# A change to a kernel

A Trainium2 kernel in raw Bass. Each change is traced through the code before it is run; then its result is given, and at the end why.

## The inputs

From the reference program:

~~~python
D_MODEL = 1024
BATCH = 1
SEQ = 256
DEPTH = 2
DEC_BATCH = 8
DEC_SEQ = 4
PAST_LEN = 2048
PAGE_SIZE = 128
N_MIXERS = 2
N_A_LAYERS = (DEPTH + 1) // 2
N_B_LAYERS = DEPTH // 2
D_RNN = D_MODEL
N_RG_BLOCKS = 16
RG_BLOCK = D_RNN // N_RG_BLOCKS
RG_CONV_W = 4
RG_C = 8.0
D_CONV = D_MODEL
CONF_CONV_W = 31
N_KEYS = 128
N_EXPERTS = N_KEYS * N_KEYS
N_RHEADS = 8
D_KEY = 256
D_HALF = D_KEY // 2
TOPK = 16
EXPERT_BLOCK = 128
EPS = 1e-6
kernel_name = 'hawk_conformer_peer_hybrid_step'
~~~

The reference program's inputs, by name, type and shape:

~~~text
x_prompt: float32 [1, 256, 1024]
x_sample: float32 [8, 4, 1024]
state_rglru_h: float32 [1, 8, 1024]
state_rglru_conv: float32 [1, 8, 3, 1024]
state_conformer_conv: float32 [1, 8, 30, 1024]
norm_mix: float32 [2, 1024]
norm_ffn: float32 [2, 1024]
norm_final: float32 [1024]
rg_w_in: float32 [1, 1024, 2048]
rg_conv_w: float32 [1, 4, 1024]
rg_conv_b: float32 [1, 1024]
rg_w_a: float32 [1, 16, 64, 64]
rg_b_a: float32 [1, 1024]
rg_w_i: float32 [1, 16, 64, 64]
rg_b_i: float32 [1, 1024]
rg_lambda: float32 [1, 1024]
rg_w_out: float32 [1, 1024, 1024]
cf_w_pw1: float32 [1, 1024, 2048]
cf_b_pw1: float32 [1, 2048]
cf_dw_w: float32 [1, 31, 1024]
cf_dw_b: float32 [1, 1024]
cf_ln_g: float32 [1, 1024]
cf_ln_b: float32 [1, 1024]
cf_w_pw2: float32 [1, 1024, 1024]
cf_b_pw2: float32 [1, 1024]
peer_w_q: float32 [2, 1024, 2048]
peer_sub_keys: float32 [2, 8, 2, 128, 128]
peer_u: float32 [2, 16384, 1024]
peer_v: float32 [2, 16384, 1024]
~~~

## The kernel

This version passes the check below. Parts that the changes do not touch are left out, as marked.

~~~python
from contextlib import ExitStack
import concourse.bass as bass
from concourse import mybir
ALU = mybir.AluOpType
ACT = mybir.ActivationFunctionType
AX_X = mybir.AxisListType.X
F32 = mybir.dt.float32
F32R = mybir.dt.float32r
BF16 = mybir.dt.bfloat16
U32 = mybir.dt.uint32
P = 128
D = 1024
CH = D // P
TP = 256
NSEQ, SL = 8, 4
TS = NSEQ * SL
T = TP + TS
RG_W, CF_W = 4, 31
SIDE_TAPS = 18
HEADS, KEYS, TOPK = 8, 128, 16
GROUPS = 2 * HEADS
PICKS = HEADS * TOPK
EPS = 1e-6
RG_C = 8.0
LOWEST = -3.0e38
DEPTH = 2
SLOTS = 4
LEAD = 3
HT = 64
HS = 36
BLOCKS = ((0, HS), (HS, HT), (HT, HT + HS), (HT + HS, 2 * HT))
IN0, IN_N = 0, 16
OUT0, OUT_N = 16, 8
Q0, Q_N = 24, 16
UA0 = 40
STREAM_V = ((104, 1), (136, 3), (232, 1), (264, 1))
# ... lines 37 to 51 left out
LAYER = layer_slabs()
SLABS = len(LAYER)
TOTAL = DEPTH * SLABS
PASSES = 5
PASS_HALF = (0, 1, 0, 1, 0)
PASS_ENDS = [max(r for r, s in enumerate(LAYER) if s[0] == "V" and s[3] == p) for p in range(PASSES)]
PASS_STARTS = [min(r for r, s in enumerate(LAYER) if s[0] == "V" and s[3] == p) for p in range(PASSES)]
V_AT = [r for r, s in enumerate(LAYER) if s[0] == "V"]
V_INDEX = {r: i for i, r in enumerate(V_AT)}
U_INDEX = {r: i for i, r in enumerate(r for r, s in enumerate(LAYER) if s[0] == "U")}
PAIRS = len(V_INDEX)
POOL_END = 46
GTOK = (12, 16, 12, 16)
GCH = [T // t for t in GTOK]
GATE0 = [sum(GCH[:b]) for b in range(4)]
GATES = sum(GCH)
ROUTED = 76
def gate_schedule():
    at = []
    for b in range(4):
        kind = [(s[0], s[2] // HT * 2 + (s[2] % HT >= HS)) if s[0] in "UV" else None for s in LAYER]
        made = max(r for r, k in enumerate(kind) if k == ("U", b))
        first = ROUTED if b == 0 else made + 1
        last = min(r for r, k in enumerate(kind) if k == ("V", b)) - 4
        if b == 1:
            first = min(r for r, k in enumerate(kind) if k == ("V", 0))
        room = [1.5 if LAYER[r][0] == "V" else 2.3 for r in range(first, last + 1)]
        total, done, r = sum(room), 0.0, first - 1
        for c in range(GCH[b]):
            while done <= total * c / GCH[b] and r < last:
                r += 1
                done += room[r - first]
            at.append(r)
    return at
ONEHOTS_AT = gate_schedule()
USE_IN, USE_Q, USE_U, USES = 0, 8, 16, 80
X_OUT, X_ALL = 8, 8 + 4 * PASSES
SUM_MIX, SUM_FFN, SUM_MEAN, SUM_VAR, SUM_FINAL = (0, 2), (1, 5), 3, 4, 6
SQ_ACT = {0: 1, 1: 9, 2: 13, 4: 14, 5: 22, 6: 26}
SQ_DVE = {0: 1, 2: 2, 4: 3, 6: 4}
SRC_MIX, SRC_LRU, SRC_FFN = (0, 3 * CH), CH, (2 * CH, 4 * CH + 3)
SRC_CONV, SRC_CENTRED, SRC_SCALED, SRC_FINAL = 4 * CH + 1, 4 * CH + 2, 4 * CH + 3, 5 * CH + 3
PUB_MIX, PUB_OUT, PUB_FFN = (0, 3), (1, 4), (2, 5)
CF_STORES = 1 + CH
TERMS = 3
SCORED = 9
TURN_AT = (72, 74)
EXP_AT = (54, 67, 73)
PICKS_AT = (73, 75)
# ... lines 101 to 107 left out
NCOL = _n
EXT = TP + RG_W - 1 + NSEQ * (SL + RG_W - 1)
EXT_S = TP + RG_W - 1
ZEXT = TP + CF_W - 1 + NSEQ * (SL + CF_W - 1)
ZEXT_S = TP + CF_W - 1
ZROW = SL + CF_W - 1
def build(nc, x0, stream, cols_d, keys_d, blocks_d, cstate_d, y_d, h_d, rgc_d, cfp_d, cfs_d):
    with ExitStack() as ctx:
        def sb(name, shape, dt=F32):
            return ctx.enter_context(nc.sbuf_tensor(name, shape, dt))
        def sem(name):
            return ctx.enter_context(nc.semaphore(name))
        x = sb("x", [P, CH, T])
        act_hi = sb("act_hi", [P, CH, T], F32R)
# ... lines 122 to 133 left out
        ones = sb("ones", [P, P])
        rstd = sb("rstd", [P, T])
# ... lines 136 to 139 left out
        h_last = sb("h_last", [P, CH, 1 + NSEQ])
        rg_last = sb("rg_last", [P, CH, 1 + NSEQ, RG_W - 1])
        flat = hidden[:, :, :].rearrange("p a t -> p (a t)")
        def view(base, lo, *dims):
            n = 1
            for d in dims:
                n *= d
            v = base[:, lo:lo + n]
            names = "abcd"[:len(dims)]
            if len(dims) > 1:
                v = v.rearrange(f"p ({' '.join(names)}) -> p {' '.join(names)}",
                                **dict(zip(names, dims)))
            return v
        CT = CH * T
# ... lines 154 to 160 left out
        z_ext = view(flat, 0, CH, ZEXT)
        cv = view(flat, CH * ZEXT, CH, T)
        sq_cf = view(flat, CH * ZEXT + CT, CH, T)
        glu_gate = view(flat, CH * ZEXT + 2 * CT, 2, T)
        mean = view(flat, CH * ZEXT + 2 * CT + 2 * T, T)
        Q_SLOT, TOP_SLOT, SCORE_SLOT = 16, 44, 48
        q_t = view(flat, Q_SLOT * T, GROUPS, T)
        TOPS = (2 * GROUPS + 4) * TOPK
# ... lines 169 to 172 left out
        A, B, C, E = 0, 2304, 4352, 6400
        work_f = work[:, :]
        work_b = work[:, :].bitcast(BF16)
        sq = view(work_f, A, CH, T)
        keys = view(work_f, B, GROUPS, KEYS)
        blocks = view(work_f, C, 2, CH, P)
        cstate = view(work_f, C, CH, NSEQ, CF_W - 1)
        conv_prod = view(work_f, E, NSEQ, SL, CF_W)
        diag = view(work_f, A, SIDE_TAPS, P)
        cv_odd = view(work_f, C, TP)
        cand = [view(work_f, A, h, TOPK * TOPK) for h in (HEADS, HEADS, 2)]
        best = [view(work_f, E, h, TOPK) for h in (HEADS, HEADS, 2)]
        pos = [view(work_f, E + 128, h, TOPK).bitcast(U32) for h in (HEADS, HEADS, 2)]
# ... lines 186 to 193 left out
        def onehot_views(b, buf):
            base, tok, n = 2 * (C, B)[buf], GTOK[b], BLOCKS[b][1] - BLOCKS[b][0]
            j = view(work_b, base, tok // 2, KEYS, 2)
            mask = view(work_b, base + tok * KEYS, tok // 2, n, 2)
            terms = [view(work_b, base + tok * (KEYS + (k + 1) * n), tok // 2, n, 2) for k in range(TERMS)]
            assert tok * (KEYS + (TERMS + 1) * n) <= 4096
            return j, mask, terms
        ps = ctx.enter_context(nc.psum_tensor("ps", [P, 8, 512], F32))
        LIN, NORM, GBANK, ACC = 0, 2, 2, 4
        SMP_BANK = 7
        def score_bank(u):
            return 2 + u % 5
        landed = [sem(f"landed_{k}") for k in range(SLOTS)]
        w_hi_ready = sem("w_hi_ready")
        lo_by_pool = sem("lo_by_pool")
        lo_by_dve = sem("lo_by_dve")
        slab_used = sem("slab_used")
        evacuated = [sem("evacuated_0"), sem("evacuated_1")]
        acc_done = sem("acc_done")
        loaded = sem("loaded")
        loaded_l = sem("loaded_l")
        consts_ready = sem("consts_ready")
        x_updated = sem("x_updated")
        sq_act = sem("sq_act")
        sq_dve = sem("sq_dve")
        summed = sem("summed")
        std_ready = sem("std_ready")
        src_ready = sem("src_ready")
        silu_ready = sem("silu_ready")
        act_hi_ready = sem("act_hi_ready")
# ... lines 224 to 244 left out
        step = sem("step")
        glu_ready = sem("glu_ready")
        diag_ready = sem("diag_ready")
        tap_added = sem("tap_added")
        taps_read = sem("taps_read")
        stored = sem("stored")
        states_ready = sem("states_ready")
        states_out = sem("states_out")
        block = ctx.enter_context(nc.Block())
        def pairs(v):
            return v.rearrange("p a (n two) -> p a n two", two=2)
        def per_token(v, shape):
            return v.rearrange("p (a two) -> p a two", two=2).unsqueeze(2).to_broadcast(shape)
        def of_token(v, t):
            return v[:, t // 2, :, t % 2]
        def col(name, c, n=1):
            return cols[:, COLS[name] + c:COLS[name] + c + n]
        def by_pool(n):
            return n % SLABS < POOL_END
        def lo_ready(n):
            L, r = n // SLABS, n % SLABS
            if by_pool(n):
                return lo_by_pool, POOL_END * L + r + 1
            return lo_by_dve, (SLABS - POOL_END) * L + r - POOL_END + 1
        def slots_of(r):
            e = LAYER[r][2] % HT
            return slice(e, e + (1 if LAYER[r][0] == "U" else 2))
        def block_of(r):
            e = LAYER[r][2]
            return 2 * (e // HT) + (e % HT >= HS)
        @block.sync
        def _(sp):
            sp.dma_start(x[:, :, :], x0).then_inc(loaded, 16)
            sp.dma_start(cols[:, :], cols_d).then_inc(loaded, 16)
            for n in range(TOTAL):
                if n >= SLOTS:
                    ready, count = lo_ready(n - SLOTS)
                    sp.wait_ge(ready, count)
                place = n // SLABS * SLABS + LAYER[n % SLABS][1]
                sp.dma_start(land[:, n % SLOTS, :], stream[place]).then_inc(landed[n % SLOTS], 16)
            for c in range(CH):
                sp.wait_ge(src_ready, SRC_FINAL + c + 1)
                sp.dma_start(y_d[:, c, :], sq[:, c, :]).then_inc(stored, 16)
            sp.wait_ge(stored, 16 * (CH + CF_STORES))
            sp.wait_ge(states_out, 32)
        @block.gpsimd
        def _(pool):
            nc.gpsimd.memset(ones[:, :], 1.0).then_inc(consts_ready, 1)
            nc.gpsimd.memset(ident[:, :], 0.0).then_inc(consts_ready, 1)
            nc.gpsimd.memset(blocks, 0.0).then_inc(consts_ready, 1)
            nc.gpsimd.iota(iota[:, :], pattern=[[1, KEYS]], base=0, channel_multiplier=0,
                           allow_small_or_imprecise_dtypes=True).then_inc(consts_ready, 1)
            pool.wait_ge(consts_ready, 4)
            nc.gpsimd.affine_select(out=ident[:, :], in_=ident[:, :], compare_op=ALU.not_equal,
                                    fill=1.0, base=0, pattern=[[-1, P]],
                                    channel_multiplier=1).then_inc(consts_ready, 1)
            for n in range(TOTAL):
                if by_pool(n):
                    k = n % SLOTS
                    pool.wait_ge(w_hi_ready, n + 1)
                    nc.gpsimd.tensor_tensor(w_lo[:, k, :], land[:, k, :], w_hi[:, k, :].bitcast(F32),
                                            ALU.subtract).then_inc(lo_by_pool, 1)
        @block.scalar
        def _(act):
            def tap_diagonals(c):
                for k in range(SIDE_TAPS):
                    if c:
                        act.wait_ge(tap_added, SIDE_TAPS * (c - 1) + k + 1)
                    nc.scalar.activation(diag[:, k, :], ident[:, :], ACT.Copy,
                                         scale=col("cf_dw_w", k * CH + c)).then_inc(diag_ready, 1)
            def split(n):
                if n >= TOTAL:
                    return
                m = n % SLOTS
                act.wait_ge(landed[m], 16 * (n // SLOTS) + 16)
                if n >= SLOTS:
                    act.wait_ge(slab_used, n - SLOTS + 1)
                nc.scalar.copy(w_hi[:, m, :], land[:, m, :]).then_inc(w_hi_ready, 1)
            def square(c, x_count):
                act.wait_ge(x_updated, x_count)
                nc.scalar.activation(sq[:, c, :], x[:, c, :], ACT.Square).then_inc(sq_act, 1)
            def root(n):
                act.wait_ge(summed, n + 1)
                nc.scalar.activation(rstd[:, :], ps[:, NORM, 0:T], ACT.Sqrt, bias=EPS,
                                     scale=1.0 / D).then_inc(std_ready, 1)
            def publish(ready, base):
                for c in range(CH):
                    act.wait_ge(ready, base + c + 1)
                    nc.scalar.copy(act_hi[:, c, :], sq[:, c, :]).then_inc(act_hi_ready, 1)
            def layer(L):
                base = L * SLABS
                use = L * USES
                def used(r):
                    act.wait_ge(slab_used, base + r + 1)
# ... lines 339 to 374 left out
                else:
                    for n in range(IN_N):
# ... lines 377 to 382 left out
                        if c >= 2:
                            act.wait_ge(evacuated[1], use + USE_IN + c - 1)
                        nc.scalar.activation(glu_gate[:, c % 2, :], ps[:, LIN, 0:T], ACT.Sigmoid,
                                             bias=col("cf_b_pw1", CH + c)).then_inc(evacuated[0], 1)
                    act.wait_ge(evacuated[1], use + USE_Q)
                    act.dma_start(cfp_d, z_ext[:, :, ZEXT_S - (CF_W - 1):ZEXT_S]).then_inc(stored, 16)
                    for c in range(CH):
                        act.dma_start(cfs_d[:, c], z_ext[:, c, ZEXT_S:ZEXT].rearrange(
                            "p (s w) -> p s w", s=NSEQ)[:, :, SL:]).then_inc(stored, 16)
                    act.wait_ge(summed, SUM_MEAN + 1)
                    nc.scalar.activation(mean, ps[:, NORM, 0:T], ACT.Copy,
                                         scale=1.0 / D).then_inc(std_ready, 1)
                    act.wait_ge(src_ready, SRC_CENTRED)
                    nc.scalar.activation(sq_cf[:, 0:4, :], cv[:, 0:4, :], ACT.Square).then_inc(sq_act, 1)
                    root(SUM_VAR)
                    act.wait_ge(src_ready, SRC_SCALED)
                    for c in range(CH):
                        nc.scalar.activation(sq[:, c, :], cv[:, c, :], ACT.Silu,
                                             bias=col("cf_ln_b", c),
                                             scale=col("cf_ln_g", c)).then_inc(silu_ready, 1)
                    publish(silu_ready, 0)
                for n in range(OUT_N):
                    split(base + OUT0 + n + LEAD)
                    if n:
                        square(n - 1, X_ALL * L + n)
                square(CH - 1, X_ALL * L + X_OUT)
                root(SUM_FFN[L])
                if L == 0:
                    act.wait_ge(states_ready, 3 + CH)
                    act.dma_start(h_d, h_last[:, :, :]).then_inc(states_out, 16)
                    act.dma_start(rgc_d, rg_last[:, :, :, :]).then_inc(states_out, 16)
                publish(src_ready, SRC_FFN[L])
                def scores_out(b):
                    for u in (2 * b, 2 * b + 1):
                        act.wait_ge(scored, SCORED * L + u + 1)
                        nc.scalar.copy(scores[u % 2][:, 4 * b:4 * b + 4, :].rearrange("p g k -> p (g k)"),
                                       ps[:, score_bank(u), :]).then_inc(scores_copied, 1)
                    if b == 3:
                        act.wait_ge(scored, SCORED * (L + 1))
                        nc.scalar.copy(scores[2].rearrange("p g k -> p (g k)"),
                                       ps[:, SMP_BANK, :]).then_inc(scores_copied, 1)
                for n in range(Q_N):
                    split(base + Q0 + n + LEAD)
                    if n % 4 == 1 and n > 1:
                        scores_out(n // 4 - 1)
                    used(Q0 + n)
                    nc.scalar.copy(q_t[:, n, :], ps[:, LIN + n % 2, 0:T]).then_inc(evacuated[n % 2], 1)
                if L == 1:
                    act.wait_ge(stored, 16 * CF_STORES)
                for r in range(UA0, SLABS):
                    kind = LAYER[r][0]
# ... lines 434 to 441 left out
                        nc.scalar.copy(g_hi[:, ring:ring + 2, :],
                                       hidden[:, slots_of(r + 1), :]).then_inc(g_hi_ready, 1)
                    split(base + r + LEAD)
                    if r == UA0 + 1:
                        scores_out(3)
                    for u in range(2):
                        if r == PICKS_AT[u]:
# ... lines 449 to 479 left out
            act.wait_ge(loaded, 32)
            nc.scalar.activation(sq[:, 0:4, :], x[:, 0:4, :], ACT.Square).then_inc(sq_act, 1)
            layer(0)
            act.dma_start(keys, keys_d[1]).then_inc(loaded_l, 16)
            act.dma_start(cstate, cstate_d).then_inc(loaded_l, 16)
            layer(1)
            for c in range(4):
                square(c, X_ALL * DEPTH - 3 + c)
            root(SUM_FINAL)
        @block.tensor
        def _(pe):
            def column_sum(n, src, waits):
                for s, v in waits:
                    pe.wait_ge(s, v)
                for c in range(CH):
                    mm = nc.tensor.matmul(ps[:, NORM, 0:T], ones[:, :], src[:, c, :],
                                          start=(c == 0), stop=(c == CH - 1))
                mm.then_inc(summed, 1)
            def sum_chunk(c, start, stop):
                return nc.tensor.matmul(ps[:, NORM, 0:T], ones[:, :], sq[:, c, :], start=start, stop=stop)
            def late_sum(n, early):
                if early:
                    pe.wait_ge(sq_dve, SQ_DVE[n])
                    for c in range(4, CH):
                        sum_chunk(c, c == 4, False)
                else:
                    for c in range(4):
                        pe.wait_ge(sq_act, SQ_ACT[n] - 3 + c)
                        mm = sum_chunk(c, False, c == 3)
                    mm.then_inc(summed, 1)
            def three_terms(out, wsl, slot, hi, lo, start, stop):
                nc.tensor.matmul(out, w_hi[:, slot, wsl], hi, start=start, stop=False)
                nc.tensor.matmul(out, w_lo[:, slot, wsl], hi, start=False, stop=False)
                return nc.tensor.matmul(out, w_hi[:, slot, wsl], lo, start=False, stop=stop)
            def linear(n, bank, read, count, published=None):
                ready, at = lo_ready(n)
                pe.wait_ge(ready, at)
                if count:
                    pe.wait_ge(read, count)
                for c in range(CH):
                    if published is not None:
                        pe.wait_ge(act_lo_ready, published * CH + c + 1)
                    mm = three_terms(ps[:, LIN + bank, 0:T], slice(c * P, c * P + P), n % SLOTS,
                                     act_hi[:, c, :], act_lo[:, c, :], c == 0, c == CH - 1)
                mm.then_inc(slab_used, 1)
# ... lines 525 to 531 left out
                def term(ii, c):
                    return three_terms(ps[:, ACC + c, 0:T], slice(ii * 512 + c * P, ii * 512 + c * P + P), m,
                                       g_hi[:, ring + ii, :], g_lo[:, ring + ii, :],
                                       first and ii == 0, last and ii == 1)
# ... lines 536 to 561 left out
            def conv_taps(c):
                pe.wait_ge(glu_ready, c + 1)
                if c >= 2:
                    pe.wait_ge(taps_read, c - 1)
                for k in range(SIDE_TAPS):
                    pe.wait_ge(diag_ready, SIDE_TAPS * c + k + 1)
                    nc.tensor.matmul(ps[:, NORM + c % 2, 0:TP], diag[:, k, :], z_ext[:, c, k:k + TP],
                                     start=(k == 0), stop=(k == SIDE_TAPS - 1)).then_inc(tap_added, 1)
# ... lines 570 to 587 left out
            def turn_picks(L, u):
                pe.wait_ge(picks_ready, 3 * L + u + 1)
                pe.wait_ge(scores_copied, SCORED * (L + 1))
                for kind in range(3):
                    mm = nc.tensor.transpose(ps[:, ACC + u, kind * P:kind * P + P], picks_tok[:, u, kind, :],
                                             ident[:, :])
                mm.then_inc(picks_turned, 1)
            def layer(L):
                base = L * SLABS
                use = L * USES
                if L == 0:
                    column_sum(SUM_MIX[L], sq, ((sq_act, SQ_ACT[0]), (sq_dve, SQ_DVE[0])))
                else:
                    late_sum(SUM_MIX[L], False)
                for n in range(IN_N):
                    linear(base + IN0 + n, n % 2, evacuated[n % 2], use + USE_IN + n // 2,
                           PUB_MIX[L] if n == 0 else None)
                    if L == 1 and n % 2 and n > 1:
                        conv_taps(n // 2 - 1)
                if L == 1:
                    conv_taps(CH - 1)
                if L == 0:
                    pe.wait_ge(loaded_l, 16 * 5)
                    for c in range(CH):
                        pe.wait_ge(conv_done, c + 1)
# ... lines 613 to 615 left out
                            nc.tensor.matmul(ps[:, NORM + m, 0:T], blocks[:, m, c, :], xc[:, c, :],
                                             start=True, stop=True).then_inc(block_done, 1)
                else:
                    column_sum(SUM_MEAN, cv, ((src_ready, SRC_CONV),))
                    column_sum(SUM_VAR, sq_cf, ((sq_act, SQ_ACT[SUM_VAR]), (sq_dve, SQ_DVE[SUM_VAR])))
                sums = SUM_FFN[L]
                for n in range(OUT_N):
                    if n < 2:
# ... lines 624 to 661 left out
        def _(dve):
            steps = [0]
            V = nc.vector
            def did(ins):
                steps[0] += 1
                ins.then_inc(step, 1)
            def settle():
                dve.wait_ge(step, steps[0])
            def invert(n):
                dve.wait_ge(std_ready, n + 1)
                did(V.reciprocal(rstd[:, :], rstd[:, :]))
                settle()
            def normed(n, name, c0):
                invert(n)
                for c in range(CH):
                    V.scalar_tensor_tensor(out=sq[:, c, :], in0=x[:, c, :], scalar=col(name, c0 + c),
                                           in1=rstd[:, :], op0=ALU.mult,
                                           op1=ALU.mult).then_inc(src_ready, 1)
            def publish(n):
                for c in range(CH):
                    dve.wait_ge(act_hi_ready, n * CH + c + 1)
                    V.tensor_tensor(act_lo[:, c, :], sq[:, c, :], act_hi[:, c, :].bitcast(F32),
                                    ALU.subtract).then_inc(act_lo_ready, 1)
# ... lines 685 to 715 left out
            def seqs(v):
                return v.rearrange("p (s w) -> p s w", s=NSEQ)
            def rg_mixer():
# ... lines 719 to 780 left out
                V.tensor_copy(h_last[:, :, 1:],
                              r_h[:, :, TP:T].rearrange("p c (s w) -> p c s w", s=NSEQ)[:, :, :, SL - 1]
                              ).then_inc(states_ready, 1)
            def add_taps(c):
                dve.wait_ge(tap_added, SIDE_TAPS * (c + 1))
                V.tensor_tensor(cv[:, c, 0:TP], ps[:, NORM + c % 2, 0:TP], cv[:, c, 0:TP],
                                ALU.add).then_inc(taps_read if c < CH - 1 else src_ready, 1)
            def conformer():
                for c in range(CH):
                    dve.wait_ge(slab_used, SLABS + IN0 + 2 * c + 2)
                    dve.wait_ge(evacuated[0], USES + USE_IN + c + 1)
                    b = col("cf_b_pw1", c)
                    V.scalar_tensor_tensor(out=z_ext[:, c, CF_W - 1:ZEXT_S], in0=ps[:, LIN + 1, 0:TP],
                                           scalar=b, in1=glu_gate[:, c % 2, 0:TP],
                                           op0=ALU.add, op1=ALU.mult).then_inc(glu_ready, 1)
                    V.scalar_tensor_tensor(
                        out=seqs(z_ext[:, c, ZEXT_S:ZEXT])[:, :, CF_W - 1:],
                        in0=seqs(ps[:, LIN + 1, TP:T]), scalar=b, in1=seqs(glu_gate[:, c % 2, TP:T]),
                        op0=ALU.add, op1=ALU.mult).then_inc(evacuated[1], 1)
                    settle()
                    dve.wait_ge(glu_ready, c + 1)
                    dve.wait_ge(evacuated[1], USES + USE_IN + c + 1)
                    wk = cols[:, COLS["cf_dw_w"]:COLS["cf_dw_w"] + CF_W * CH].rearrange(
                        "p (k c) -> p c k", c=CH)[:, c, :]
                    zs = z_ext[:, c, ZEXT_S:ZEXT]
                    for t in range(SL):
                        did(V.tensor_tensor(conv_prod[:, :, t, :], seqs(zs)[:, :, t:t + CF_W],
                                            wk.unsqueeze(1).to_broadcast([P, NSEQ, CF_W]), ALU.mult))
                    sums = [cv[:, c, 0:TP], cv_odd]
                    for k in range(SIDE_TAPS, CF_W):
                        src, w = z_ext[:, c, k:k + TP], col("cf_dw_w", k * CH + c)
                        dst = sums[(k - SIDE_TAPS) % 2]
                        if k == SIDE_TAPS:
                            did(V.tensor_scalar(dst, src, w, col("cf_dw_b", c), ALU.mult, ALU.add))
                        elif k == SIDE_TAPS + 1:
                            did(V.tensor_scalar(dst, src, w, None, ALU.mult))
                        else:
                            dve.wait_ge(step, steps[0] - 1)
                            did(V.scalar_tensor_tensor(out=dst, in0=src, scalar=w, in1=dst,
                                                       op0=ALU.mult, op1=ALU.add))
                        if k == CF_W // 2 + SIDE_TAPS // 2:
                            did(V.tensor_reduce(seqs(cv[:, c, TP:T]), conv_prod, AX_X, ALU.add))
                    settle()
                    did(V.tensor_tensor(sums[0], sums[0], sums[1], ALU.add))
                    did(V.tensor_scalar(cv[:, c, TP:T], cv[:, c, TP:T], col("cf_dw_b", c), None, ALU.add))
                    settle()
                    if c:
                        add_taps(c - 1)
                dve.wait_ge(taps_read, CH - 1)
                add_taps(CH - 1)
                dve.wait_ge(std_ready, SUM_MEAN + 1)
                dve.wait_ge(src_ready, SRC_CONV)
                V.tensor_tensor(cv, cv, mean.unsqueeze(1).to_broadcast([P, CH, T]),
                                ALU.subtract).then_inc(src_ready, 1)
                dve.wait_ge(src_ready, SRC_CENTRED)
                V.tensor_tensor(sq_cf[:, 4:8, :], cv[:, 4:8, :], cv[:, 4:8, :], ALU.mult).then_inc(sq_dve, 1)
                invert(SUM_VAR)
                V.tensor_tensor(cv, cv, rstd[:, :].unsqueeze(1).to_broadcast([P, CH, T]),
                                ALU.mult).then_inc(src_ready, 1)
                publish(PUB_OUT[1])
            def add_projection(L):
                for n in range(OUT_N):
                    dve.wait_ge(slab_used, L * SLABS + OUT0 + n + 1)
                    bias = 0.0 if L == 0 else col("cf_b_pw2", n)
                    V.scalar_tensor_tensor(out=x[:, n, :], in0=ps[:, LIN + n % 2, 0:T], scalar=bias,
                                           in1=x[:, n, :], op0=ALU.add, op1=ALU.add).then_inc(x_updated, 1)
            def split_lo(n):
                if n >= TOTAL or by_pool(n):
                    return
                k = n % SLOTS
                dve.wait_ge(w_hi_ready, n + 1)
                V.tensor_tensor(w_lo[:, k, :], land[:, k, :], w_hi[:, k, :].bitcast(F32),
                                ALU.subtract).then_inc(lo_by_dve, 1)
# ... lines 854 to 872 left out
            def second_level(L, u, next_lo):
                H = cand[u].shape[1]
# ... lines 875 to 945 left out
            def soften(L, u):
                H = cand[u].shape[1]
# ... lines 948 to 972 left out
            def apply(L, b, c):
                g = GATES * L + GATE0[b] + c
                lo, hi = BLOCKS[b]
                if c == 0:
                    for k in range(2):
                        dve.wait_ge(evacuated[k], L * USES + USE_U + hi // 2)
                dve.wait_ge(expanded, g + 1)
                tok = hidden[:, lo % HT:lo % HT + hi - lo, c * GTOK[b]:(c + 1) * GTOK[b]]
                V.tensor_tensor(tok, ps[:, GBANK + g % 2, 0:GTOK[b] * (hi - lo)].rearrange(
                    "p (t i) -> p i t", t=GTOK[b]), tok, ALU.mult).then_inc(gated, 1)
            def add_acc(L, p):
                for c in range(4):
                    if c < 3:
                        dve.wait_ge(acc_done, 3 * (PASSES * L + p) + c + 1)
                    else:
                        dve.wait_ge(slab_used, SLABS * L + PASS_ENDS[p] + 1)
                    dst = x[:, 4 * PASS_HALF[p] + c, :]
                    V.tensor_tensor(dst, ps[:, ACC + c, 0:T], dst, ALU.add).then_inc(x_updated, 1)
# ... lines 991 to 995 left out
                def next_lo():
                    split_lo(lo_next[0])
                    lo_next[0] += 1
                def some_lo():
                    skipped[0] += 1
                    if skipped[0] % 4 == 0:
                        next_lo()
# ... lines 1003 to 1068 left out
            add_projection(0)
            peer(0)
            did(V.memset(z_ext[:, :, 0:CF_W - 1], 0.0))
            dve.wait_ge(loaded_l, 16 * 7)
            for c in range(CH):
                did(V.tensor_copy(seqs(z_ext[:, c, ZEXT_S:ZEXT])[:, :, 0:CF_W - 1], cstate[:, c, :, :]))
            normed(SUM_MIX[1], "norm_mix", CH)
            publish(PUB_MIX[1])
            settle()
            conformer()
            add_projection(1)
            peer(1)
            normed(SUM_FINAL, "norm_final", 0)
def _columns(v):
    return v.reshape(-1, CH, P).transpose(2, 0, 1).reshape(P, -1)
def _linear_slabs(w):
    return w.reshape(CH, P, -1, P).transpose(2, 1, 0, 3).reshape(-1, P, D)
def _layer_slabs(np, w_in, order, w_out, w_q, u, v):
    w_in = _linear_slabs(w_in)[order]
    u = u.reshape(P, P, CH, P).transpose(0, 3, 2, 1).reshape(2, HT, P, D)
    v = v.reshape(2, HT // 2, 2, P, 2, 512).transpose(0, 4, 1, 3, 2, 5).reshape(2, 2, HT // 2, P, D)
    mix = np.concatenate([v[0, 1][:, None], u[1].reshape(HT // 2, 2, P, D)], axis=1).reshape(-1, P, D)
    return [w_in, _linear_slabs(w_out), _linear_slabs(w_q), u[0], v[0, 0], mix, v[1, 0], v[1, 1]]
def kernel(**inputs):
# ... lines 1093 to 1097 left out
    first = list(range(CH))
# ... lines 1099 to 1124 left out
    args = [nc.dram_tensor(f"{k}_dram", v.shape, f32, kind="ExternalInput").ap() for k, v in arrays.items()]
    outs = {"y_t": (P, CH, T), "h_t": (P, CH, 1 + NSEQ), "rgc_t": (P, CH, 1 + NSEQ, RG_W - 1),
            "cfp_t": (P, CH, CF_W - 1), "cfs_t": (P, CH, NSEQ, CF_W - 1)}
    args += [nc.dram_tensor(f"{k}_dram", v, f32, kind="ExternalOutput").ap() for k, v in outs.items()]
# ... lines 1129 to 1138 left out
~~~

## The check

Each version is built for the chip and then run in the instruction-level simulator with its race detector on. The run must end, and the outputs must be finite and agree with the reference within bounds. A version can fail by a data race, a semaphore race, a deadlock, NaN or inf, wrong values, a read of memory that it has not written, or a refusal by the build. The simulator fills memory that was never written with NaN and refuses most reads of bytes that still belong to an earlier tile.

## Change 1, to the kernel above

~~~diff
--- before.py
+++ after.py
@@ -16,7 +16,7 @@
 TS = NSEQ * SL
 T = TP + TS
 RG_W, CF_W = 4, 31
-SIDE_TAPS = 18
+SIDE_TAPS = 15
 HEADS, KEYS, TOPK = 8, 128, 16
 GROUPS = 2 * HEADS
 PICKS = HEADS * TOPK
@@ -61,6 +61,7 @@
 U_INDEX = {r: i for i, r in enumerate(r for r, s in enumerate(LAYER) if s[0] == "U")}
 PAIRS = len(V_INDEX)
 POOL_END = 46
+BY_POOL = [n % SLABS < POOL_END and not SLABS + LEAD <= n < SLABS + OUT0 for n in range(TOTAL)]
 GTOK = (12, 16, 12, 16)
 GCH = [T // t for t in GTOK]
 GATE0 = [sum(GCH[:b]) for b in range(4)]
@@ -86,11 +87,11 @@
 ONEHOTS_AT = gate_schedule()
 USE_IN, USE_Q, USE_U, USES = 0, 8, 16, 80
 X_OUT, X_ALL = 8, 8 + 4 * PASSES
-SUM_MIX, SUM_FFN, SUM_MEAN, SUM_VAR, SUM_FINAL = (0, 2), (1, 5), 3, 4, 6
-SQ_ACT = {0: 1, 1: 9, 2: 13, 4: 14, 5: 22, 6: 26}
-SQ_DVE = {0: 1, 2: 2, 4: 3, 6: 4}
-SRC_MIX, SRC_LRU, SRC_FFN = (0, 3 * CH), CH, (2 * CH, 4 * CH + 3)
-SRC_CONV, SRC_CENTRED, SRC_SCALED, SRC_FINAL = 4 * CH + 1, 4 * CH + 2, 4 * CH + 3, 5 * CH + 3
+SUM_MIX, SUM_FFN, SUM_PIVOT, SUM_MEAN, SUM_VAR, SUM_FINAL = (0, 2), (1, 6), 3, 4, 5, 7
+SQ_ACT = {0: 1, 1: 9, 2: 13, 5: 21, 6: 29, 7: 33}
+SQ_DVE = {0: 1, 2: 2, 7: 3}
+SRC_MIX, SRC_LRU, SRC_FFN, SRC_FINAL = (0, 3 * CH), CH, (2 * CH, 4 * CH), 5 * CH
+PIVOT = 4
 PUB_MIX, PUB_OUT, PUB_FFN = (0, 3), (1, 4), (2, 5)
 CF_STORES = 1 + CH
 TERMS = 3
@@ -162,7 +163,9 @@
         cv = view(flat, CH * ZEXT, CH, T)
         sq_cf = view(flat, CH * ZEXT + CT, CH, T)
         glu_gate = view(flat, CH * ZEXT + 2 * CT, 2, T)
-        mean = view(flat, CH * ZEXT + 2 * CT + 2 * T, T)
+        pivot = view(flat, CH * ZEXT + 2 * CT + 2 * T, T)
+        mean = view(flat, CH * ZEXT + 2 * CT + 3 * T, T)
+        var = view(flat, CH * ZEXT + 2 * CT + 4 * T, T)
         Q_SLOT, TOP_SLOT, SCORE_SLOT = 16, 44, 48
         q_t = view(flat, Q_SLOT * T, GROUPS, T)
         TOPS = (2 * GROUPS + 4) * TOPK
@@ -179,7 +182,7 @@
         cstate = view(work_f, C, CH, NSEQ, CF_W - 1)
         conv_prod = view(work_f, E, NSEQ, SL, CF_W)
         diag = view(work_f, A, SIDE_TAPS, P)
-        cv_odd = view(work_f, C, TP)
+        cv_side = view(work_f, C, 2, 2, TP)
         cand = [view(work_f, A, h, TOPK * TOPK) for h in (HEADS, HEADS, 2)]
         best = [view(work_f, E, h, TOPK) for h in (HEADS, HEADS, 2)]
         pos = [view(work_f, E + 128, h, TOPK).bitcast(U32) for h in (HEADS, HEADS, 2)]
@@ -247,6 +250,11 @@
         diag_ready = sem("diag_ready")
         tap_added = sem("tap_added")
         taps_read = sem("taps_read")
+        side_ready = sem("side_ready")
+        cv_ready = sem("cv_ready")
+        centred = sem("centred")
+        var_ready = sem("var_ready")
+        scaled = sem("scaled")
         stored = sem("stored")
         states_ready = sem("states_ready")
         states_out = sem("states_out")
@@ -259,13 +267,9 @@
             return v[:, t // 2, :, t % 2]
         def col(name, c, n=1):
             return cols[:, COLS[name] + c:COLS[name] + c + n]
-        def by_pool(n):
-            return n % SLABS < POOL_END
         def lo_ready(n):
-            L, r = n // SLABS, n % SLABS
-            if by_pool(n):
-                return lo_by_pool, POOL_END * L + r + 1
-            return lo_by_dve, (SLABS - POOL_END) * L + r - POOL_END + 1
+            made = BY_POOL[:n + 1].count(BY_POOL[n])
+            return (lo_by_pool if BY_POOL[n] else lo_by_dve), made
         def slots_of(r):
             e = LAYER[r][2] % HT
             return slice(e, e + (1 if LAYER[r][0] == "U" else 2))
@@ -299,7 +303,7 @@
                                     fill=1.0, base=0, pattern=[[-1, P]],
                                     channel_multiplier=1).then_inc(consts_ready, 1)
             for n in range(TOTAL):
-                if by_pool(n):
+                if BY_POOL[n]:
                     k = n % SLOTS
                     pool.wait_ge(w_hi_ready, n + 1)
                     nc.gpsimd.tensor_tensor(w_lo[:, k, :], land[:, k, :], w_hi[:, k, :].bitcast(F32),
@@ -312,6 +316,27 @@
                         act.wait_ge(tap_added, SIDE_TAPS * (c - 1) + k + 1)
                     nc.scalar.activation(diag[:, k, :], ident[:, :], ACT.Copy,
                                          scale=col("cf_dw_w", k * CH + c)).then_inc(diag_ready, 1)
+            def side_taps(c):
+                act.wait_ge(glu_ready, c + 1)
+                if c >= 2:
+                    act.wait_ge(cv_ready, c - 1)
+                for s in range(2):
+                    k = SIDE_TAPS + s
+                    w, src = col("cf_dw_w", k * CH + c), z_ext[:, c, k:k + TP]
+                    if s:
+                        ins = nc.scalar.activation(cv_side[:, c % 2, s, :], src, ACT.Copy, scale=w)
+                    else:
+                        ins = nc.scalar.activation(cv_side[:, c % 2, s, :], src, ACT.Identity, scale=w,
+                                                   bias=col("cf_dw_b", c))
+                ins.then_inc(side_ready, 1)
+            def store_state(n):
+                if n == 0:
+                    act.wait_ge(evacuated[1], USES + USE_Q)
+                    act.dma_start(cfp_d, z_ext[:, :, ZEXT_S - (CF_W - 1):ZEXT_S]).then_inc(stored, 16)
+                elif n <= CH:
+                    c = n - 1
+                    act.dma_start(cfs_d[:, c], z_ext[:, c, ZEXT_S:ZEXT].rearrange(
+                        "p (s w) -> p s w", s=NSEQ)[:, :, SL:]).then_inc(stored, 16)
             def split(n):
                 if n >= TOTAL:
                     return
@@ -384,33 +409,34 @@
                             act.wait_ge(evacuated[1], use + USE_IN + c - 1)
                         nc.scalar.activation(glu_gate[:, c % 2, :], ps[:, LIN, 0:T], ACT.Sigmoid,
                                              bias=col("cf_b_pw1", CH + c)).then_inc(evacuated[0], 1)
-                    act.wait_ge(evacuated[1], use + USE_Q)
-                    act.dma_start(cfp_d, z_ext[:, :, ZEXT_S - (CF_W - 1):ZEXT_S]).then_inc(stored, 16)
+                        if c == CH - 1:
+                            act.wait_ge(summed, SUM_PIVOT + 1)
+                            nc.scalar.activation(pivot, ps[:, ACC, 0:T], ACT.Copy,
+                                                 scale=1.0 / (PIVOT * P)).then_inc(std_ready, 1)
+                        if c:
+                            side_taps(c - 1)
+                    side_taps(CH - 1)
                     for c in range(CH):
-                        act.dma_start(cfs_d[:, c], z_ext[:, c, ZEXT_S:ZEXT].rearrange(
-                            "p (s w) -> p s w", s=NSEQ)[:, :, SL:]).then_inc(stored, 16)
+                        act.wait_ge(centred, c + 1)
+                        nc.scalar.activation(sq_cf[:, c, :], cv[:, c, :], ACT.Square).then_inc(sq_act, 1)
                     act.wait_ge(summed, SUM_MEAN + 1)
-                    nc.scalar.activation(mean, ps[:, NORM, 0:T], ACT.Copy,
+                    nc.scalar.activation(mean, ps[:, ACC, 0:T], ACT.Copy,
                                          scale=1.0 / D).then_inc(std_ready, 1)
-                    act.wait_ge(src_ready, SRC_CENTRED)
-                    nc.scalar.activation(sq_cf[:, 0:4, :], cv[:, 0:4, :], ACT.Square).then_inc(sq_act, 1)
-                    root(SUM_VAR)
-                    act.wait_ge(src_ready, SRC_SCALED)
+                    act.wait_ge(var_ready, 1)
+                    nc.scalar.activation(rstd[:, :], var, ACT.Sqrt, bias=EPS).then_inc(std_ready, 1)
                     for c in range(CH):
+                        act.wait_ge(scaled, c + 1)
                         nc.scalar.activation(sq[:, c, :], cv[:, c, :], ACT.Silu,
                                              bias=col("cf_ln_b", c),
                                              scale=col("cf_ln_g", c)).then_inc(silu_ready, 1)
-                    publish(silu_ready, 0)
+                        act.wait_ge(silu_ready, c + 1)
+                        nc.scalar.copy(act_hi[:, c, :], sq[:, c, :]).then_inc(act_hi_ready, 1)
                 for n in range(OUT_N):
                     split(base + OUT0 + n + LEAD)
                     if n:
                         square(n - 1, X_ALL * L + n)
                 square(CH - 1, X_ALL * L + X_OUT)
                 root(SUM_FFN[L])
-                if L == 0:
-                    act.wait_ge(states_ready, 3 + CH)
-                    act.dma_start(h_d, h_last[:, :, :]).then_inc(states_out, 16)
-                    act.dma_start(rgc_d, rg_last[:, :, :, :]).then_inc(states_out, 16)
                 publish(src_ready, SRC_FFN[L])
                 def scores_out(b):
                     for u in (2 * b, 2 * b + 1):
@@ -427,6 +453,13 @@
                         scores_out(n // 4 - 1)
                     used(Q0 + n)
                     nc.scalar.copy(q_t[:, n, :], ps[:, LIN + n % 2, 0:T]).then_inc(evacuated[n % 2], 1)
+                    if L == 1:
+                        store_state(n)
+                    elif n == 0:
+                        act.wait_ge(states_ready, 3 + CH)
+                        act.dma_start(h_d, h_last[:, :, :]).then_inc(states_out, 16)
+                    elif n == 2:
+                        act.dma_start(rgc_d, rg_last[:, :, :, :]).then_inc(states_out, 16)
                 if L == 1:
                     act.wait_ge(stored, 16 * CF_STORES)
                 for r in range(UA0, SLABS):
@@ -442,6 +475,9 @@
                         nc.scalar.copy(g_hi[:, ring:ring + 2, :],
                                        hidden[:, slots_of(r + 1), :]).then_inc(g_hi_ready, 1)
                     split(base + r + LEAD)
+                    if r == PASS_STARTS[3] + 24 and L == 0:
+                        act.dma_start(keys, keys_d[1]).then_inc(loaded_l, 16)
+                        act.dma_start(cstate, cstate_d).then_inc(loaded_l, 16)
                     if r == UA0 + 1:
                         scores_out(3)
                     for u in range(2):
@@ -480,20 +516,17 @@
             act.wait_ge(loaded, 32)
             nc.scalar.activation(sq[:, 0:4, :], x[:, 0:4, :], ACT.Square).then_inc(sq_act, 1)
             layer(0)
-            act.dma_start(keys, keys_d[1]).then_inc(loaded_l, 16)
-            act.dma_start(cstate, cstate_d).then_inc(loaded_l, 16)
             layer(1)
             for c in range(4):
                 square(c, X_ALL * DEPTH - 3 + c)
             root(SUM_FINAL)
         @block.tensor
         def _(pe):
-            def column_sum(n, src, waits):
-                for s, v in waits:
-                    pe.wait_ge(s, v)
-                for c in range(CH):
-                    mm = nc.tensor.matmul(ps[:, NORM, 0:T], ones[:, :], src[:, c, :],
-                                          start=(c == 0), stop=(c == CH - 1))
+            def column_sum(src, ready, count, bank, chunks=CH):
+                for c in range(chunks):
+                    pe.wait_ge(ready, count + c + 1)
+                    mm = nc.tensor.matmul(ps[:, bank, 0:T], ones[:, :], src[:, c, :],
+                                          start=(c == 0), stop=(c == chunks - 1))
                 mm.then_inc(summed, 1)
             def sum_chunk(c, start, stop):
                 return nc.tensor.matmul(ps[:, NORM, 0:T], ones[:, :], sq[:, c, :], start=start, stop=stop)
@@ -596,7 +629,11 @@
                 base = L * SLABS
                 use = L * USES
                 if L == 0:
-                    column_sum(SUM_MIX[L], sq, ((sq_act, SQ_ACT[0]), (sq_dve, SQ_DVE[0])))
+                    pe.wait_ge(sq_act, SQ_ACT[0])
+                    pe.wait_ge(sq_dve, SQ_DVE[0])
+                    for c in range(CH):
+                        mm = sum_chunk(c, c == 0, c == CH - 1)
+                    mm.then_inc(summed, 1)
                 else:
                     late_sum(SUM_MIX[L], False)
                 for n in range(IN_N):
@@ -604,6 +641,8 @@
                            PUB_MIX[L] if n == 0 else None)
                     if L == 1 and n % 2 and n > 1:
                         conv_taps(n // 2 - 1)
+                    if L == 1 and n == 2 * PIVOT + 5:
+                        column_sum(cv, cv_ready, 0, ACC, PIVOT)
                 if L == 1:
                     conv_taps(CH - 1)
                 if L == 0:
@@ -616,8 +655,18 @@
                             nc.tensor.matmul(ps[:, NORM + m, 0:T], blocks[:, m, c, :], xc[:, c, :],
                                              start=True, stop=True).then_inc(block_done, 1)
                 else:
-                    column_sum(SUM_MEAN, cv, ((src_ready, SRC_CONV),))
-                    column_sum(SUM_VAR, sq_cf, ((sq_act, SQ_ACT[SUM_VAR]), (sq_dve, SQ_DVE[SUM_VAR])))
+                    for c in range(CH):
+                        pe.wait_ge(centred, c + 1)
+                        if c == 0:
+                            pe.wait_ge(std_ready, SUM_PIVOT + 1)
+                        mm = nc.tensor.matmul(ps[:, ACC, 0:T], ones[:, :], cv[:, c, :],
+                                              start=(c == 0), stop=(c == CH - 1))
+                        if c == CH - 1:
+                            mm.then_inc(summed, 1)
+                        pe.wait_ge(sq_act, SQ_ACT[SUM_VAR] - CH + c + 1)
+                        mm = nc.tensor.matmul(ps[:, ACC + 1, 0:T], ones[:, :], sq_cf[:, c, :],
+                                              start=(c == 0), stop=(c == CH - 1))
+                    mm.then_inc(summed, 1)
                 sums = SUM_FFN[L]
                 for n in range(OUT_N):
                     if n < 2:
@@ -677,8 +726,8 @@
                     V.scalar_tensor_tensor(out=sq[:, c, :], in0=x[:, c, :], scalar=col(name, c0 + c),
                                            in1=rstd[:, :], op0=ALU.mult,
                                            op1=ALU.mult).then_inc(src_ready, 1)
-            def publish(n):
-                for c in range(CH):
+            def publish(n, chunks=range(CH)):
+                for c in chunks:
                     dve.wait_ge(act_hi_ready, n * CH + c + 1)
                     V.tensor_tensor(act_lo[:, c, :], sq[:, c, :], act_hi[:, c, :].bitcast(F32),
                                     ALU.subtract).then_inc(act_lo_ready, 1)
@@ -781,12 +830,8 @@
                 V.tensor_copy(h_last[:, :, 1:],
                               r_h[:, :, TP:T].rearrange("p c (s w) -> p c s w", s=NSEQ)[:, :, :, SL - 1]
                               ).then_inc(states_ready, 1)
-            def add_taps(c):
-                dve.wait_ge(tap_added, SIDE_TAPS * (c + 1))
-                V.tensor_tensor(cv[:, c, 0:TP], ps[:, NORM + c % 2, 0:TP], cv[:, c, 0:TP],
-                                ALU.add).then_inc(taps_read if c < CH - 1 else src_ready, 1)
             def conformer():
-                for c in range(CH):
+                def glu(c):
                     dve.wait_ge(slab_used, SLABS + IN0 + 2 * c + 2)
                     dve.wait_ge(evacuated[0], USES + USE_IN + c + 1)
                     b = col("cf_b_pw1", c)
@@ -797,7 +842,11 @@
                         out=seqs(z_ext[:, c, ZEXT_S:ZEXT])[:, :, CF_W - 1:],
                         in0=seqs(ps[:, LIN + 1, TP:T]), scalar=b, in1=seqs(glu_gate[:, c % 2, TP:T]),
                         op0=ALU.add, op1=ALU.mult).then_inc(evacuated[1], 1)
-                    settle()
+                def tap(c, k, dst, add):
+                    return V.scalar_tensor_tensor(out=dst, in0=z_ext[:, c, k:k + TP],
+                                                  scalar=col("cf_dw_w", k * CH + c), in1=add,
+                                                  op0=ALU.mult, op1=ALU.add)
+                def conv(c):
                     dve.wait_ge(glu_ready, c + 1)
                     dve.wait_ge(evacuated[1], USES + USE_IN + c + 1)
                     wk = cols[:, COLS["cf_dw_w"]:COLS["cf_dw_w"] + CF_W * CH].rearrange(
@@ -806,38 +855,66 @@
                     for t in range(SL):
                         did(V.tensor_tensor(conv_prod[:, :, t, :], seqs(zs)[:, :, t:t + CF_W],
                                             wk.unsqueeze(1).to_broadcast([P, NSEQ, CF_W]), ALU.mult))
-                    sums = [cv[:, c, 0:TP], cv_odd]
-                    for k in range(SIDE_TAPS, CF_W):
-                        src, w = z_ext[:, c, k:k + TP], col("cf_dw_w", k * CH + c)
-                        dst = sums[(k - SIDE_TAPS) % 2]
-                        if k == SIDE_TAPS:
-                            did(V.tensor_scalar(dst, src, w, col("cf_dw_b", c), ALU.mult, ALU.add))
-                        elif k == SIDE_TAPS + 1:
-                            did(V.tensor_scalar(dst, src, w, None, ALU.mult))
-                        else:
+                    products = steps[0]
+                    dve.wait_ge(side_ready, c + 1)
+                    first, second = cv_side[:, c % 2, 0, :], cv_side[:, c % 2, 1, :]
+                    side = range(SIDE_TAPS + 2, SIDE_TAPS + 8)
+                    for k in side:
+                        dst = (first, second)[k % 2]
+                        if k - side[0] >= 2:
                             dve.wait_ge(step, steps[0] - 1)
-                            did(V.scalar_tensor_tensor(out=dst, in0=src, scalar=w, in1=dst,
-                                                       op0=ALU.mult, op1=ALU.add))
-                        if k == CF_W // 2 + SIDE_TAPS // 2:
-                            did(V.tensor_reduce(seqs(cv[:, c, TP:T]), conv_prod, AX_X, ALU.add))
+                        did(tap(c, k, dst, dst))
+                    dve.wait_ge(step, products)
+                    did(V.tensor_reduce(seqs(cv[:, c, TP:T]), conv_prod, AX_X, ALU.add))
+                    split_lo(SLABS + IN0 + 2 * c + 3 + LEAD)
+                    dve.wait_ge(tap_added, SIDE_TAPS * (c + 1))
                     settle()
-                    did(V.tensor_tensor(sums[0], sums[0], sums[1], ALU.add))
+                    k = side[-1] + 1
+                    tap(c, k, cv[:, c, 0:TP], ps[:, NORM + c % 2, 0:TP]).then_inc(taps_read, 1)
+                    did(V.tensor_tensor(first, first, second, ALU.add))
                     did(V.tensor_scalar(cv[:, c, TP:T], cv[:, c, TP:T], col("cf_dw_b", c), None, ALU.add))
+                    dve.wait_ge(taps_read, c + 1)
+                    for k in range(k + 1, CF_W):
+                        dst = (first, cv[:, c, 0:TP])[k % 2]
+                        dve.wait_ge(step, steps[0] - 1)
+                        did(tap(c, k, dst, dst))
                     settle()
-                    if c:
-                        add_taps(c - 1)
-                dve.wait_ge(taps_read, CH - 1)
-                add_taps(CH - 1)
+                    V.tensor_tensor(cv[:, c, 0:TP], cv[:, c, 0:TP], first, ALU.add).then_inc(cv_ready, 1)
+                def centre(c):
+                    dve.wait_ge(std_ready, SUM_PIVOT + 1)
+                    dve.wait_ge(cv_ready, c + 1)
+                    V.tensor_tensor(cv[:, c, :], cv[:, c, :], pivot, ALU.subtract).then_inc(centred, 1)
+                split_lo(SLABS + IN0 + LEAD)
+                split_lo(SLABS + IN0 + 1 + LEAD)
+                glu(0)
+                for c in range(CH):
+                    split_lo(SLABS + IN0 + 2 * c + 2 + LEAD)
+                    if c < CH - 1:
+                        glu(c + 1)
+                    conv(c)
+                    if c > PIVOT:
+                        for k in range(3 * (c - PIVOT - 1), min(3 * (c - PIVOT), c + 1)):
+                            centre(k)
                 dve.wait_ge(std_ready, SUM_MEAN + 1)
-                dve.wait_ge(src_ready, SRC_CONV)
-                V.tensor_tensor(cv, cv, mean.unsqueeze(1).to_broadcast([P, CH, T]),
-                                ALU.subtract).then_inc(src_ready, 1)
-                dve.wait_ge(src_ready, SRC_CENTRED)
-                V.tensor_tensor(sq_cf[:, 4:8, :], cv[:, 4:8, :], cv[:, 4:8, :], ALU.mult).then_inc(sq_dve, 1)
+                did(V.tensor_tensor(var, mean, mean, ALU.mult))
+                settle()
+                dve.wait_ge(summed, SUM_VAR + 1)
+                V.scalar_tensor_tensor(out=var, in0=ps[:, ACC + 1, 0:T], scalar=1.0 / D, in1=var,
+                                       op0=ALU.mult, op1=ALU.subtract).then_inc(var_ready, 1)
+                def level(c):
+                    did(V.tensor_tensor(cv[:, c, :], cv[:, c, :], mean, ALU.subtract))
+                dve.wait_ge(centred, CH)
+                level(0)
+                level(1)
                 invert(SUM_VAR)
-                V.tensor_tensor(cv, cv, rstd[:, :].unsqueeze(1).to_broadcast([P, CH, T]),
-                                ALU.mult).then_inc(src_ready, 1)
-                publish(PUB_OUT[1])
+                for c in range(CH):
+                    V.tensor_tensor(cv[:, c, :], cv[:, c, :], rstd[:, :], ALU.mult).then_inc(scaled, 1)
+                    if c + 2 < CH:
+                        level(c + 2)
+                    if c >= 2:
+                        publish(PUB_OUT[1], range(c - 2, c - 1))
+                    settle()
+                publish(PUB_OUT[1], range(CH - 2, CH))
             def add_projection(L):
                 for n in range(OUT_N):
                     dve.wait_ge(slab_used, L * SLABS + OUT0 + n + 1)
@@ -845,7 +922,7 @@
                     V.scalar_tensor_tensor(out=x[:, n, :], in0=ps[:, LIN + n % 2, 0:T], scalar=bias,
                                            in1=x[:, n, :], op0=ALU.add, op1=ALU.add).then_inc(x_updated, 1)
             def split_lo(n):
-                if n >= TOTAL or by_pool(n):
+                if n >= TOTAL or BY_POOL[n]:
                     return
                 k = n % SLOTS
                 dve.wait_ge(w_hi_ready, n + 1)
@@ -1069,11 +1146,11 @@
             add_projection(0)
             peer(0)
             did(V.memset(z_ext[:, :, 0:CF_W - 1], 0.0))
+            normed(SUM_MIX[1], "norm_mix", CH)
+            publish(PUB_MIX[1])
             dve.wait_ge(loaded_l, 16 * 7)
             for c in range(CH):
                 did(V.tensor_copy(seqs(z_ext[:, c, ZEXT_S:ZEXT])[:, :, 0:CF_W - 1], cstate[:, c, :, :]))
-            normed(SUM_MIX[1], "norm_mix", CH)
-            publish(PUB_MIX[1])
             settle()
             conformer()
             add_projection(1)
~~~

### Trace

1. Hunks in order.
- `SIDE_TAPS` 18→15.
- `BY_POOL` hands layer-1 slabs 3..15 to the Vector engine.
- `SUM_*`, `SQ_*`, `SRC_*` are renumbered; `PIVOT = 4`.
- New `pivot`, `mean`, `var` views in `hidden`; `cv_side` replaces `cv_odd` at C.
- Semaphores `side_ready`, `cv_ready`, `centred`, `var_ready`, `scaled`.
- `lo_ready` counts from `BY_POOL`.
- ScalarE gets `side_taps`, `store_state`, the pivot copy, per-chunk squares and a fused Silu/publish; the state stores move into the Q loop; the `keys`/`cstate` loads move into layer 0.
- TensorE sums go to banks ACC (4) and ACC+1 (5).
- VectorE: `conformer` is rewritten as `glu`, `conv`, `centre`, `level`; the cstate copy comes after `publish`.

2. Is every tap taken once? TensorE has k 0..14, ScalarE 15 and 16, `side = range(17, 23)` has 17..22, `k = side[-1] + 1` is 23, and the last loop has 24..30: 31 in all. The bias enters once, through Identity on `first`; the sample columns get theirs from `tensor_scalar`. `first + second` precedes k=24, and the final add joins `first` to `cv`. The sum is right.

3. Are the counts right?
- `std_ready` and `summed`: layer 0 gives 2, layer-1 mix 3, pivot 4, mean 5, var 6, FFN 7, final 8, matching indices 3,4,5,6,7.
- `sq_act`: 13 before the conformer, +8 = 21, +8 = 29, +4 = 33. `sq_dve` loses one, so final is 3.
- `src_ready`: 32 before FFN of layer 1 = 4*CH, and 40 at the end.
- TensorE waits `SQ_ACT[SUM_VAR] - CH + c + 1` = 14+c, the first square being the 14th.
All agree.

4. Who makes the lo halves? The Vector engine calls `split_lo` on 3, 4, then 5+2c before `glu(c+1)` and 6+2c within `conv(c)`. At c=0: 5, 6. At c=3: 11, 12. At c=5: 15, then 16, which returns because `BY_POOL[16]` holds. The order rises, so `BY_POOL[:n + 1].count(...)` matches. Slot reuse: `w_hi_ready` n+1 follows ScalarE's `slab_used` wait for n-4, so TensorE has left the `w_lo` slot. SP reloads `land` only after the same lo count. The calls from `peer(0)` are partly left out; a LEAD of 3 would end at slab SLABS+2, just short of the handed-over range, but this is not printed.

5. Can the new order deadlock? First trip: `split_lo(4)` needs ScalarE's split at n=1, which needs slab 0 used; slab 0's lo is from Pool. `glu(0)` needs slab 1 and sigmoid 0. `linear(3)` needs lo 3 and `evacuated[1]` = 81 from `glu(0)`. Then `glu(1)` needs slab 3 used; the sigmoid of chunk 1 precedes `side_taps(0)`, which needs only `glu_ready` 1. `conv(0)` waits `side_ready` 1 and 15 taps, made after `linear(3)`. The place of `tap_diagonals` is left out; in either half of a pair it waits only for the taps of chunk c-1, which TensorE issues after `linear(2c+1)`, whose lo was made two trips before.
Middle trip c=3: `split_lo(11)` needs ScalarE's split at n=8 (slab 7 used); `conv_taps(3)` needs `taps_read` 2, given in `conv(1)`. It closes.

6. Does the pivot form a cycle? TensorE at n=13 runs `conv_taps(5)` (`taps_read` ≥ 4) and then `column_sum(cv, cv_ready, 0, ACC, PIVOT)` (`cv_ready` ≥ 4, given by `conv(3)`). `linear(14)` needs lo 14, made in `conv(4)`. ScalarE at c=7 then has its slab and `summed` 4. The Vector engine first waits for the pivot in `centre(0)` after `conv(5)`; `glu(6)`, which `linear(15)` needs, was issued earlier. `side_taps(6)` comes after the pivot copy, and `conv(6)` after `centre(2)`. Last trip: `conv_taps(7)` needs `taps_read` 6, given in `conv(5)`; `side_taps(7)` needs `cv_ready` 6, also from `conv(5)`. `centre` covers 0..2, 3..5, 6..7. No cycle.

7. Same-engine reads in `conv(c)`. The Trainium skill's Vector engine page says the DRAIN does not make a same-engine read-after-write safe. k=17 and 18 read ScalarE data under `side_ready`. k=19 waits `steps[0] - 1`, so k=17 has finished. k=23 follows `settle()`. k=24 waits until `first + second` is complete, the newer `tensor_scalar` being on the sample columns. k=25 reads `cv` after `taps_read` c+1. k=26 waits for k=24. `settle()` precedes the last add. Chains hold.
The s=0 activation has no increment. The skill's PSUM page calls the ScalarE queue strict FIFO, and `side_ready` is attached to the later activation of equal size. Does that cover `first`? Completion order is not spelled out for ScalarE, so a small doubt stays.

8. `cv_side` memory: C = 4352 + 4*256 ends at 5376, under E = 6400. It overlaps `cstate` (to 6272); the copies out of `cstate` settle before `glu(0)`, and `side_taps` waits `glu_ready`. Reuse at c≥2 waits `cv_ready` c-1, after both halves of chunk c-2 were read. Diagonals end at 1920, below B.
The `hidden` views: ZEXT = 558, z_ext ends at 4464, cv 6768, sq_cf 9072, gate 9648, pivot 9936, mean 10224, var 10512, under TOP_SLOT at 12672. No overlap among live views.

9. PSUM. The pivot sum in bank 4 is copied by ScalarE; TensorE waits `SUM_PIVOT + 1` before `start` on it again. Mean and square groups are in banks 4 and 5, so neither `start` clears the other's bits. The k=23 tap reads bank 2 + c%2 while TensorE fills the other; c+2 waits for `taps_read`. Each Vector operation has one PSUM input.

10. In-place `cv`. `centre(0..3)` overwrites what the pivot sum reads, but waits `std_ready` 4, after `summed`. `level(c)` follows `summed` 6, which needs every square read and every `cv` matmul, and `centred` 8. In the last loop chunk c was levelled two trips before and settled; c=0,1 are settled by `invert`. `publish` of c-2 waits for act_hi made from `scaled` c-1, given earlier. Variance is E[(y-p)²] minus the squared mean of y-p, with a pivot scale of 1/512; cancellation is mild. EPS is added at the root.

11. Moved stores. Is z_ext intact while stored in the Q loop? `q_t` starts at 16*288 = 4608, above 4464. All nine stores are issued by n=8, and `act.wait_ge(stored, 16 * CF_STORES)` precedes the U slabs. `h_last` and `rg_last` are tensors of their own.

12. Early loads. `keys` fills B (2304..4352) and `cstate` C, where one-hot buffers lie. The load comes at `PASS_STARTS[3] + 24`. Gates of block 3 are scheduled at least 4 slabs before its first V slab; if pass 3 starts with block 2 (18 slabs), block 3 starts at +18, and ScalarE copying `g_hi` from gated slots would be past the last one-hot read. `layer_slabs`, `onehots` and the `g_hi` waits are left out, so this is consistent but not proved. `loaded_l` still reaches 7, and the wait for 5 belongs to the early part of layer 0.

13. Legality: Identity takes bias and scale columns as the Silu call does; `var` is an SBUF input; Pool gains nothing touching PSUM.

14. No fault is met in the printed lines. The riskiest access is the early load over B and C, where the one-hot accesses are left out. Among the printed ones it is `centre` overwriting `cv`, closed by `dve.wait_ge(std_ready, SUM_PIVOT + 1)`. The forecast is a pass, with the load's timing the main remaining doubt.

Verdict before the run: it passes the check (chance of passing: 80 in 100).

### Result

The version passed the check. It also gave the right result on a Trainium2 chip.

## Why change 1 passed

A near version deadlocked:

~~~text
DeadlockException: Deadlock detected!
simulate(): machine quiescent with 17 timeline(s) still parked — deadlock:
  core 0 I-1367: parked on SemWait { wait: SyncWait { sync_type: semaphore, id: 104, ant_name: Some("w_hi_ready"), wait_mode: sem_ge_imm, wait_value: Some(316), wait_reg: None }, receive_overhead_ns: 35 }
  core 0 I-17477: parked on SemWait { wait: SyncWait { sync_type: semaphore, id: 144, ant_name: Some("glu_ready"), wait_mode: sem_ge_imm, wait_value: Some(8), wait_reg: None }, receive_overhead_ns: 12 }
[cut]
~~~

From that version to this one:

~~~diff
--- before.py
+++ after.py
@@ -410,10 +410,11 @@
                         nc.scalar.activation(glu_gate[:, c % 2, :], ps[:, LIN, 0:T], ACT.Sigmoid,
                                              bias=col("cf_b_pw1", CH + c)).then_inc(evacuated[0], 1)
+                        if c == CH - 1:
+                            act.wait_ge(summed, SUM_PIVOT + 1)
+                            nc.scalar.activation(pivot, ps[:, ACC, 0:T], ACT.Copy,
+                                                 scale=1.0 / (PIVOT * P)).then_inc(std_ready, 1)
                         if c:
                             side_taps(c - 1)
                     side_taps(CH - 1)
-                    act.wait_ge(summed, SUM_PIVOT + 1)
-                    nc.scalar.activation(pivot, ps[:, ACC, 0:T], ACT.Copy,
-                                         scale=1.0 / (PIVOT * P)).then_inc(std_ready, 1)
                     for c in range(CH):
                         act.wait_ge(centred, c + 1)
@@ -641,5 +642,5 @@
                     if L == 1 and n % 2 and n > 1:
                         conv_taps(n // 2 - 1)
-                    if L == 1 and n == 2 * PIVOT + 3:
+                    if L == 1 and n == 2 * PIVOT + 5:
                         column_sum(cv, cv_ready, 0, ACC, PIVOT)
                 if L == 1:
~~~

The pivot is the easiest place for a cycle. VectorE stops in `centre(0)`, after `conv(5)`, at `dve.wait_ge(std_ready, SUM_PIVOT + 1)`; `glu(7)` is issued only later, just before `conv(6)`. ScalarE must therefore publish the pivot before it waits for the last chunk.

The line that keeps this right is `if c == CH - 1:` around the pivot copy, ahead of `side_taps(c - 1)`. At c=7 the sigmoid input comes from `linear` n=14. TensorE issues that after the n=13 `column_sum`, which needs `cv_ready` 4 from `conv(3)`. Nothing there needs `glu(7)`.

In the near version the copy stood after `side_taps(CH - 1)`, whose `act.wait_ge(glu_ready, c + 1)` asks for 8. VectorE had given 7 and was waiting for `std_ready` 4, which only that copy would raise. The message shows I-17477 parked on `glu_ready` 8, which fits that ScalarE wait; TensorE's `conv_taps(7)` waits for the same count, and the printed part does not name the engine. I-1367, parked on `w_hi_ready` 316, is likely Pool waiting for a split that ScalarE issues after the conformer.

The rule comes from the code: each engine's stream is in order, and two streams each wait for a later instruction of the other. Moving the sum from n=11 to n=13 does not bear on this cycle; that edit alone was not run.

The trace in hindsight. The forecast was right. Step 6 decided it: "`side_taps(6)` comes after the pivot copy", with `linear(14)`, `glu(6)` and `conv(3)` placed correctly. It did not state the reverse edge, `side_taps(7)` needing `glu(7)`, which comes after `centre(2)`; that edge is the near version's cycle.

Step 3 is false at "40 at the end": `src_ready` is 40 before the final norm and 48 after it. Other recounted numbers hold.

Step 5 rested on the left-out place of `tap_diagonals`, step 4 on `peer`. Step 12 guessed the layout of pass 3 and the one-hot reads; the pass shows no race or wrong value in that run, without showing which wait orders them. Step 7's doubt about `first` produced no report and a right chip result, which is no proof of completion order.

To carry over. When a software-pipelined loop gains a mid-loop reduction that one engine awaits, check that the engine publishing it does so before any wait on work the first engine issues after that point, tracing the last trips with real counts.
